# A change to a kernel

A Trainium2 kernel in raw Bass. Each change is traced through the code before it is run; then its result is given, and at the end why.

## The inputs

From the reference program:

~~~python
D_MODEL = 2048
BATCH = 1
SEQ = 256
DEPTH = 1
CHUNK = 64
LN_EPS = 1e-5
D_LRU = 1024
N_LRU_BLOCKS = 8
LRU_BLOCK = D_LRU // N_LRU_BLOCKS
CONV_W = 4
LRU_C = 8.0
N_HEADS = 8
HEAD_DIM = 128
D_ATT = N_HEADS * HEAD_DIM
N_IDX_HEADS = 16
IDX_DIM = 64
TOPK_MAX = 256
Q_BLOCK = 128
ROPE_THETA = 500000.0
ROT_ATT = HEAD_DIM // 4
ROT_IDX = IDX_DIM // 4
D_MIX = D_LRU + D_ATT
IN_SPLITS = (D_LRU, D_LRU, D_ATT, D_ATT, D_ATT, N_IDX_HEADS * IDX_DIM, IDX_DIM, N_IDX_HEADS)
D_IN = sum(IN_SPLITS)
PEER_HEADS = 8
N_KEYS = 128
N_EXPERTS = N_KEYS * N_KEYS
PEER_KEY_DIM = 256
PEER_TOPK = 16
TOK_BLOCK = 128
DEEPNORM_ALPHA = (2.0 * DEPTH) ** 0.25
DEEPNORM_BETA = (8.0 * DEPTH) ** -0.25
kernel_name = "hybrid_rglru_dsa_peer_deepnorm_adaln"
~~~

The reference program's inputs, by name, type and shape:

~~~text
x: float32 [1, 256, 2048]
c: float32 [1, 2048]
positions: int32 [1, 256]
w_ada: float32 [1, 2048, 12288]
b_ada: float32 [1, 12288]
w_in: float32 [1, 2048, 6224]
conv_w: float32 [1, 4, 1024]
conv_b: float32 [1, 1024]
w_rg_a: float32 [1, 8, 128, 128]
b_rg_a: float32 [1, 1024]
w_rg_x: float32 [1, 8, 128, 128]
b_rg_x: float32 [1, 1024]
lru_lambda: float32 [1, 1024]
k_idx_g: float32 [1, 64]
w_out: float32 [1, 2048, 2048]
ln1_g: float32 [1, 2048]
ln1_b: float32 [1, 2048]
w_pq: float32 [1, 2048, 2048]
peer_sub_keys: float32 [1, 8, 2, 128, 128]
peer_u: float32 [1, 16384, 2048]
peer_v: float32 [1, 16384, 2048]
ln2_g: float32 [1, 2048]
ln2_b: float32 [1, 2048]
~~~

## The kernel

This version passes the check below. Parts that the changes do not touch are left out, as marked.

~~~python
from contextlib import ExitStack
import numpy as np
import concourse.bass as bass
from concourse import mybir
ALU = mybir.AluOpType
ACT = mybir.ActivationFunctionType
AX = mybir.AxisListType
F32 = mybir.dt.float32
I32 = mybir.dt.int32
U32 = mybir.dt.uint32
P = 128
SEQ = 256
TB = SEQ // P
D = 2048
KT = D // P
D_LRU = 1024
NLT = D_LRU // P
CONV_W = 4
NH, HD = 8, 128
NI, ID = 16, 64
# ... lines 21 to 34 left out
PIECE_K = 4
NPIECE = KT // PIECE_K
CW = 512
RING = 3
ARING = 4
NGR = 8
NPAIR = 4
LO, HI = 0, 1
SH1, SC1, GT1, SH2, SC2, GT2 = range(6)
# ... lines 44 to 64 stand in the diff
JOBS += [("pq", 0, "act"), ("sc", 0, "act")]
for _c in range(1, 4):
    JOBS += [("pq", _c, "act"), ("sc", _c, "act")]
JOB_AT = {(kind, i): n for n, (kind, i, _) in enumerate(JOBS)}
JOB_ENG = [e for _, _, e in JOBS]
BC_SEEN = [i for k, i, _ in JOBS if k == "bc"]
PAR_C, PAR_BADA = 0, KT
PAR_CW, PAR_CB, PAR_BA, PAR_BX, PAR_LAM = 112, 144, 152, 160, 168
# ... lines 73 to 75 left out
class Steps:
    def __init__(self, eng, sem):
        self.eng, self.sem, self.n = eng, sem, 0
# ... lines 79 to 87 left out
    def seq(self, ins):
        self.mark(ins)
        self.settle()
# ... lines 91 to 95 left out
def build_layer(nc, x, c, positions, w_ada, b_ada, w_in, conv_w, conv_b, w_rg_a, b_rg_a, w_rg_x, b_rg_x,
                lru_lambda, k_idx_g, w_out, ln1_g, ln1_b, w_pq, peer_sub_keys, peer_u, peer_v, ln2_g, ln2_b, out):
    ctx = ExitStack()
    with ctx:
        def sb(name, shape, dt=F32):
            return ctx.enter_context(nc.sbuf_tensor(name, shape, dt))
        def sem(name):
            return ctx.enter_context(nc.semaphore(name))
        arena = sb("arena", [P, 64 * 256])
        ring = arena[:, 0:RING * PIECE_K * CW].rearrange("p (s k n) -> p s k n", s=RING, k=PIECE_K)
        A0 = RING * PIECE_K * CW
        A1 = A0 + ARING * PIECE_K * CW
        aring = arena[:, A0:A1].rearrange("p (s k n) -> p s k n", s=ARING, k=PIECE_K)
        partial = arena[:, A1:A1 + 4 * CW].rearrange("p (a c n) -> p a c n", a=2, c=2)
        gathered = arena[:, :].rearrange("p (s d) -> p s d", s=NGR)
        xres = sb("xres", [P, TB, D])
        uT = sb("uT", [P, KT, SEQ])
# ... lines 113 to 118 left out
        work = [lru[:, 32 + i * D:32 + (i + 1) * D] for i in range(5)]
# ... lines 120 to 126 left out
        BC_GT1, BC_G, BC_B, BC_SC2, BC_SH2 = range(5)
# ... lines 128 to 130 left out
        bc = work + [concatT[:, NLT:KT, :].rearrange("p n t -> p (n t)")]
        subkT = concatT[:, 0:NLT, :].rearrange("p n (a t) -> p (n a) t", a=2)
        sm = sb("sm", [P, 2, 1024])
# ... lines 134 to 139 left out
        stage = small[:, 512:768].rearrange("p (a n) -> p a n", a=2)
        ident = sb("ident", [P, P])
# ... lines 142 to 147 stand in the diff
        mod = sb("mod", [P, 6 * KT])
        pos_i = sb("pos_i", [P, TB], I32)
# ... lines 150 to 157 left out
        st2 = sb("st2", [P, TB, 4, 6])
        mv = sb("mv", [P, TB, 2])
        rstd = sb("rstd", [P, TB])
# ... lines 161 to 185 left out
        def scores_of(u):
            return sm[:, u, :] if u < 2 else work[1][:, 0:1024]
        piece_landed = [sem(f"piece_landed{i}") for i in range(RING)]
# ... lines 189 to 194 stand in the diff
        x_landed = [sem(f"x_landed{i}") for i in range(TB)]
        params_landed = sem("params_landed")
# ... lines 197 to 207 left out
        var_ready = sem("var_ready")
        std_ready = sem("std_ready")
        z_ready = sem("z_ready")
        zt_scaled = sem("zt_scaled")
        sT_ready = sem("sT_ready")
# ... lines 213 to 218 left out
        qk_roped = sem("qk_roped")
# ... lines 220 to 228 left out
        z2_ready = sem("z2_ready")
        u2_ready = sem("u2_ready")
# ... lines 231 to 243 left out
        out_ready = sem("out_ready")
        SRC = {"qi": (w_in, COL_QI), "q": (w_in, COL_Q), "k": (w_in, COL_Q + 1024), "v": (w_in, COL_Q + 2048),
# ... lines 246 to 251 stand in the diff
            eng.wait_ge(psum_full, JOB_AT[name] + 1)
        def await_taken(eng, name):
            n = JOB_AT[name]
            eng.wait_ge(psum_freed[JOB_ENG[n]], JOB_ENG[0:n + 1].count(JOB_ENG[n]))
        block = ctx.enter_context(nc.Block())
        @block.sync
        def _(sp_):
            for b in range(TB):
                sp_.dma_start(xres[:, b, :], x[0, b * P:(b + 1) * P, :]).then_inc(x_landed[b], 16)
            n = 0
# ... lines 262 to 275 stand in the diff
                sp_.dma_start(out[0, b * P:(b + 1) * P, :], xres[:, b, :]).then_inc(out_landed, 16)
            sp_.wait_ge(out_landed, 16 * TB)
        @block.gpsimd
        def _(pool):
# ... lines 280 to 287 stand in the diff
                    ada_landed[n % ARING], 16)
            for n in range(ARING):
# ... lines 290 to 292 left out
            g.memset(ones[:, :], 1.0).then_inc(consts_ready, 1)
# ... lines 294 to 298 left out
                g.memset(freq[:, RA + j:RA + j + 1], f).then_inc(consts_ready, 1)
            steps.settle()
# ... lines 301 to 309 stand in the diff
            for b in range(TB):
                with pool.Fori(0, PH // 2) as r:
                    for par in range(2):
# ... lines 313 to 323 left out
        def _(act):
            s = nc.scalar
            steps = Steps(act, act_step)
            def free(ins):
                ins.then_inc(psum_freed["act"], 1)
            def row(v, n):
                return v.rearrange("l (r p) -> (l r) p", p=P)[0:n]
            act.dma_start(paramA[PAR_C:PAR_C + KT, :], c.rearrange("l (r p) -> (l r) p", p=P)).then_inc(c_landed, 16)
            act.dma_start(paramA[PAR_BADA:PAR_BADA + 96, :], row(b_ada, 96)).then_inc(c_landed, 16)
            act.dma_start(paramB[0:32, :], conv_w[0].rearrange("j (n p) -> (j n) p", p=P)).then_inc(params_landed, 16)
            for i, v in enumerate((conv_b, b_rg_a, b_rg_x, lru_lambda)):
                act.dma_start(paramB[32 + 8 * i:40 + 8 * i, :], row(v, 8)).then_inc(params_landed, 16)
# ... lines 336 to 341 left out
            await_taken(act, ("par", 0))
            s.activation(sT[:, :], parT[:, PAR_C:PAR_C + KT], ACT.Silu).then_inc(sT_ready, 1)
# ... lines 344 to 349 stand in the diff
                free(s.copy(uT[:, 8 * half:8 * half + 8, b * P:(b + 1) * P],
                            bank(("zt", i)).rearrange("p (k t) -> p k t", k=8)))
            act.wait_ge(ang_ready, 1)
            s.activation(sin[:, :, :], ang[:, :, :], ACT.Sin).then_inc(sincos_ready, 1)
            s.activation(cos[:, :, :], ang2[:, :, :], ACT.Sin).then_inc(sincos_ready, 1)
            act.wait_ge(lam_exp, 1)
            s.activation(sp[:, 1, :], sp[:, 0, :], ACT.Exp).then_inc(lam_exp, 1)
            await_job(act, ("kiwi", 0))
            free(s.copy(tok[:, :, T_KI:NT],
                        bank(("kiwi", 0)).rearrange("p (b n) -> p b n", b=TB)[:, :, 0:80]))
            def keep(kind, cc, at):
                await_job(act, (kind, cc))
                free(s.copy(tok[:, :, at + cc * CW:at + (cc + 1) * CW],
                            bank((kind, cc)).rearrange("p (b n) -> p b n", b=TB)))
            for b in range(TB):
                act.wait_ge(var_ready, TB + b + 1)
                s.activation(rstd[:, b:b + 1], rstd[:, b:b + 1], ACT.Sqrt).then_inc(std_ready, 1)
# ... lines 367 to 442 left out
            def broadcast_out(vec, slot):
                for i in range(2):
                    await_job(act, ("bc", (vec, i)))
                    free(s.copy(bc[slot][:, 1024 * i:1024 * (i + 1)], bank(("bc", (vec, i)))))
            act.dma_start(bc[BC_G], ln1_g[0].partition_broadcast(P)).then_inc(ln1_landed, 16)
            act.dma_start(bc[BC_B], ln1_b[0].partition_broadcast(P)).then_inc(ln1_landed, 16)
# ... lines 449 to 451 left out
            broadcast_out(SC2, BC_SC2)
            broadcast_out(SH2, BC_SH2)
            broadcast_out(GT2, BC_GT2)
# ... lines 455 to 465 stand in the diff
                    k = 8 * half + j
                    ins = s.activation(uT[:, k, b * P:(b + 1) * P], bank(("ut", i))[:, j * P:(j + 1) * P], ACT.Identity,
                                       bias=mod[:, SH2 * KT + k:SH2 * KT + k + 1],
                                       scale=mod[:, SC2 * KT + k:SC2 * KT + k + 1])
# ... lines 470 to 475 stand in the diff
                if i == 0:
                    act.wait_ge(z2_ready, TB)
                free(s.copy(qpT[:, 4 * i:4 * i + 4, :], bank(("pq", i)).rearrange("p (h t) -> p h t", h=4)))
                await_job(act, ("sc", i))
                free(s.copy(keyscore[:, :].rearrange("p (b n) -> p b n", b=TB)[:, :, 4 * P * i:4 * P * (i + 1)],
                            bank(("sc", i)).rearrange("p (b n) -> p b n", b=TB)))
                if i == 0:
                    await_taken(act, ("sc", 0))
                    s.copy(flat, keyscore[:, 0:256]).then_inc(stage_ready, 1)
            act.dma_start(bc[BC_G], ln2_g[0].partition_broadcast(P)).then_inc(ln2_landed, 16)
            act.dma_start(bc[BC_B], ln2_b[0].partition_broadcast(P)).then_inc(ln2_landed, 16)
            await_taken(act, ("sc", 3))
            for b in range(TB):
                with act.Fori(0, PH // 2) as r:
                    for par in range(2):
# ... lines 491 to 496 left out
                        s.activation(gel[:, par, :], dots[:, par, :], ACT.Gelu_apprx_tanh).then_inc(gel_ready, 1)
                        act.wait_ge(hk_ready, it + 1)
                        for k in range(PK):
                            act.wait_ge(v_started, it * PK + (k + PK - 8 + 2))
                            s.mul(diag[:, k // 4 % 2, k % 4, :], ident[:, :], hk[:, par, k:k + 1]).then_inc(diag_ready, 1)
            for b in range(TB):
                act.wait_ge(var_ready, 4 * TB + b + 1)
                s.activation(rstd[:, b:b + 1], rstd[:, b:b + 1], ACT.Sqrt).then_inc(std_ready, 1)
        @block.vector
        def _(dve):
            v = nc.vector
            steps = Steps(dve, dve_step)
# ... lines 509 to 515 stand in the diff
                    stats = st
                    for i in range(parts):
                        steps.mark(v.bn_stats(st[:, i, :], src[:, i * (w // parts):(i + 1) * (w // parts)]))
                    steps.settle()
                steps.seq(v.bn_aggr(mv[:, b, :], stats[:, 0:parts, :]))
                v.tensor_scalar(rstd[:, b:b + 1], mv[:, b, 1:2], EPS, None, ALU.add).then_inc(var_ready, 1)
# ... lines 522 to 534 stand in the diff
            C2 = 0.00193500518798828125
            C3 = float(TWO_PI - C1 - C2)
# ... lines 537 to 569 left out
            steps.seq(v.scalar_tensor_tensor(out=sp[:, 5, :], in0=sp[:, 5, :], scalar=2.0, in1=sp[:, 2, :],
                                             op0=ALU.mult, op1=ALU.add))
            steps.mark(v.tensor_scalar(nsp8[:, :], sp[:, 5, :], -8.0, None, ALU.mult))
# ... lines 573 to 616 stand in the diff
                cs = cos[:, :, f0:f0 + half].unsqueeze(2).to_broadcast([P, TB, heads, half])
                sn = sin[:, :, f0:f0 + half].unsqueeze(2).to_broadcast([P, TB, heads, half])
                n = TB * heads * half
# ... lines 620 to 628 left out
            await_taken(dve, ("kiwi", 0))
            for b in range(TB):
                ki = tok[:, b, T_KI:T_KI + ID]
                steps.seq(normalise(b, ki, ki))
                steps.seq(v.tensor_tensor(ki, ki, kig[:, :], ALU.mult))
            steps.seq(rope(T_KI, 1, ID, RI, RA))
# ... lines 635 to 642 stand in the diff
                await_taken(dve, ("xl", i))
                for j in range(CONV_W):
                    for n in range(4 * i, 4 * i + 4):
                        wj = parT[:, PAR_CW + j * NLT + n:PAR_CW + j * NLT + n + 1]
                        if j == 0:
                            ins = v.tensor_scalar(xc[:, n], xlp[:, n, 0:SEQ], wj, parT[:, PAR_CB + n:PAR_CB + n + 1],
                                                  ALU.mult, ALU.add)
                        else:
                            ins = v.scalar_tensor_tensor(out=xc[:, n], in0=xlp[:, n, j:j + SEQ], scalar=wj,
                                                         in1=xc[:, n], op0=ALU.mult, op1=ALU.add)
                        if j < CONV_W - 1:
                            steps.mark(ins)
                        else:
                            ins.then_inc(xc_ready, 1)
# ... lines 657 to 662 stand in the diff
                await_taken(dve, ("lg", i))
                for j in range(n):
# ... lines 665 to 668 left out
                    if h == 0:
                        ins = v.tensor_scalar(score[:, b, 0:keys], rl, wcol, None, ALU.mult)
                    else:
                        ins = v.scalar_tensor_tensor(out=score[:, b, 0:keys], in0=rl, scalar=wcol,
                                                     in1=score[:, b, 0:keys], op0=ALU.mult, op1=ALU.add)
                    if j == n - 1:
                        ins.then_inc(relu_used, 1)
# ... lines 676 to 684 left out
                    steps.seq(v.max(m8[:, :], score[:, b, 0:keys]))
                    steps.seq(v.match_replace(score[:, b, 0:keys], m8[:, :], score[:, b, 0:keys], TAKEN))
# ... lines 687 to 694 stand in the diff
            dve.wait_ge(decay_ready, NLT)
            steps.seq(v.tensor_tensor(ig[:, :, :], rg[:, :, :], rg[:, :, :], ALU.mult))
            v.scalar_tensor_tensor(out=th[:, :, :], in0=ig[:, :, :], scalar=1.0, in1=th[:, :, :], op0=ALU.add,
                                   op1=ALU.mult).then_inc(pow_ready, 1)
            dve.wait_ge(sqrt_ready, 1)
            steps.seq(v.tensor_tensor(xc[:, :, :], xc[:, :, :], th[:, :, :], ALU.mult))
            for n in range(NLT):
# ... lines 702 to 719 stand in the diff
                sc = scores_of(u).rearrange("p (h k) -> p h k", h=n)
                mx = amax[:, 8 * u:8 * u + n]
                free(v.scalar_tensor_tensor(out=sc, in0=bank(("at", u)).rearrange("p (h k) -> p h k", h=n),
# ... lines 723 to 725 left out
                await_taken(dve, ("at", u))
# ... lines 727 to 735 left out
            for u in range(len(UNITS)):
# ... lines 737 to 744 stand in the diff
                    if n:
                        await_job(dve, ("bc", BC_SEEN[n - 1]))
                    j = vec * KT + 8 * i
# ... lines 748 to 751 left out
            await_job(dve, ("pt", 1))
            diagonals(GT1)
            def residual(cc):
                await_job(dve, ("wo", cc))
# ... lines 756 to 759 left out
                await_taken(dve, ("wo", cc))
                steps.seq(v.scalar_tensor_tensor(out=xres[:, :, sl], in0=xres[:, :, sl], scalar=ALPHA, in1=tmp,
                                                 op0=ALU.mult, op1=ALU.add))
                for b in range(TB):
# ... lines 764 to 774 stand in the diff
            residual(3)
# ... lines 776 to 784 stand in the diff
            for b in range(TB):
                await_job(dve, ("ut", 2 * b + 1))
                dve.wait_ge(z2_ready, b + 1)
                steps.seq(v.tensor_tensor(u2[:, b, :], u2[:, b, :], bc[BC_SC2], ALU.mult))
                v.tensor_tensor(u2[:, b, :], u2[:, b, :], bc[BC_SH2], ALU.add).then_inc(u2_ready, 1)
            dve.wait_ge(u2_ready, TB)
# ... lines 791 to 829 left out
            for b in range(TB):
                steps.restart()
                with dve.Fori(0, PH // 2) as r:
                    for par in range(2):
                        it = r * 2 + (PH * b + par)
                        route(it, par)
                        for k in range(PK):
                            dve.wait_ge(row_landed[k % NGR], it * 64 + 16 * (k // NGR + 1))
                            v.scalar_tensor_tensor(out=gathered[:, k % NGR, :], in0=gathered[:, k % NGR, :], scalar=1.0,
                                                   in1=u2[:, b, :], op0=ALU.mult, op1=ALU.mult,
                                                   accum_out=dots[:, par, k:k + 1]).then_inc(slot_free[k % NGR], 1)
                        dve.wait_ge(gexp_ready, it + 1)
                        v.reciprocal(gsum[:, par:par + 1], gsum[:, par:par + 1]).then_inc(dots_done, 1)
                        dve.wait_ge(dots_done, it + 1)
                        dve.wait_ge(gel_ready, it + 1)
                        v.scalar_tensor_tensor(out=hk[:, par, :], in0=gexp[:, par, :], scalar=gsum[:, par:par + 1],
                                               in1=gel[:, par, :], op0=ALU.mult, op1=ALU.mult).then_inc(hk_ready, 1)
                    steps.restart()
            await_taken(dve, ("bc", (GT2, 1)))
            dve.wait_ge(ln2_landed, 32)
            for b in range(TB):
                dve.wait_ge(y_ready, b + 1)
                y = ps[:, 2 * b:2 * b + 2, :].rearrange("p a n -> p (a n)")
# ... lines 853 to 868 stand in the diff
                last.then_inc(psum_full, 1)
            def start_job(name):
                n = JOB_AT[name]
                if n >= NPAIR:
                    await_taken(pe, (JOBS[n - NPAIR][0], JOBS[n - NPAIR][1]))
                return bank(name)
            def stream(name, step):
# ... lines 876 to 884 stand in the diff
                def step(out_, k, w):
                    for b in range(TB):
                        last = t.matmul(out_[:, b * CW:(b + 1) * CW], act_T[:, k, b * P:(b + 1) * P], w,
                                        start=(k == 0), stop=(k == KT - 1))
                    return last
                return step
            def channel_step(out_, k, w):
                for j in range(4):
                    last = t.matmul(out_[:, j * SEQ:(j + 1) * SEQ], w[:, j * P:(j + 1) * P], uT[:, k, :],
                                    start=(k == 0 and j % 2 == 0), stop=(k == KT - 1), skip_group_check=True)
                return last
            def transposes(name, tiles, rows=P):
                out_ = start_job(name)
                for j, tile_ in enumerate(tiles):
                    n = tile_.shape[0]
                    last = t.transpose(out_[:, j * P:j * P + n], tile_, ident[0:n, 0:n])
                last.then_inc(psum_full, 1)
# ... lines 902 to 905 left out
            pe.wait_ge(c_landed, 32)
# ... lines 907 to 918 stand in the diff
            for b in range(TB):
                for k in range(KT):
                    last = t.matmul(out_[:, b * CW:b * CW + 80], uT[:, k, b * P:(b + 1) * P], w_tail[:, k, :],
                                    start=(k == 0), stop=(k == KT - 1))
# ... lines 923 to 935 stand in the diff
                out_ = start_job(("lg", i))
                for j in range(n):
# ... lines 938 to 940 left out
                    last = t.matmul(out_[:, o:o + keys], qiT[p0:p0 + ID, h // 2, b * P:(b + 1) * P],
# ... lines 942 to 947 stand in the diff
                out_ = start_job(("gate", i))
                pe.wait_ge(xc_ready, 2 * i + 2)
                for j in range(2):
                    for w in range(2):
                        o = (2 * j + w) * SEQ
                        last = t.matmul(out_[:, o:o + SEQ], gate_w[:, w, 2 * i + j, :], xc[:, 2 * i + j, :],
# ... lines 954 to 968 stand in the diff
                    token_transposes((kind, i), col, i)
            for u, (b, h0, n, keys) in enumerate(UNITS):
                out_ = start_job(("at", u))
                await_taken(pe, ("kt", 1))
                for j in range(n):
                    last = t.matmul(out_[:, j * keys:(j + 1) * keys], qT[:, h0 + j, b * P:(b + 1) * P],
# ... lines 975 to 981 stand in the diff
                pe.wait_ge(prob_ready, u + 1)
                transposes(("pt", u), [scores_of(u)[:, j * P:(j + 1) * P] for j in range(8)])
            def attend(u):
                b, h0, n, keys = UNITS[u]
                out_ = start_job(("pv", u))
                await_taken(pe, ("pt", u))
                await_taken(pe, ("v", 1))
                for j in range(n):
                    for i in range(keys // P):
                        last = t.matmul(out_[:, j * P:(j + 1) * P],
# ... lines 992 to 1001 left out
            def broadcast(vec):
                for i in range(2):
                    out_ = start_job(("bc", (vec, i)))
                    pe.wait_ge(diag_built, BC_SEEN.index((vec, i)) + 1)
                    for u in range(2):
                        last = t.matmul(out_[:, u * 512:(u + 1) * 512], ones[:, :],
                                        diag[:, u].rearrange("p k n -> p (k n)"), start=True, stop=True)
                    last.then_inc(psum_full, 1)
            broadcast(GT1)
# ... lines 1011 to 1020 stand in the diff
            broadcast(GT2)
# ... lines 1022 to 1024 left out
            for i in range(4):
                b, half = i // 2, i % 2
                pe.wait_ge(z2_ready, b + 1)
                transposes(("ut", i), [u2[:, b, (8 * half + k) * P:(8 * half + k + 1) * P] for k in range(8)])
            await_taken(pe, ("ut", 3))
            for c4 in range(4):
                stream(("pq", c4), channel_step)
                out_ = start_job(("sc", c4))
                await_taken(pe, ("pq", c4))
                for b in range(TB):
                    for j in range(4):
                        hp = 4 * c4 + j
                        last = t.matmul(out_[:, (4 * b + j) * P:(4 * b + j + 1) * P], qpT[:, hp, b * P:(b + 1) * P],
# ... lines 1038 to 1041 left out
            for b in range(TB):
                y = ps[:, 2 * b:2 * b + 2, :].rearrange("p a n -> p (a n)")
                for j in range(4):
                    last = t.matmul(y[:, j * 512:(j + 1) * 512], ones[:, :], zeros, start=True, stop=False,
# ... lines 1046 to 1079 left out
~~~

## The check

Each version is built for the chip and then run in the instruction-level simulator with its race detector on. The run must end, and the outputs must be finite and agree with the reference within bounds. A version can fail by a data race, a semaphore race, a deadlock, NaN or inf, wrong values, a read of memory that it has not written, or a refusal by the build. The simulator fills memory that was never written with NaN and refuses most reads of bytes that still belong to an earlier tile.

## Change 1, to the kernel above

~~~diff
--- before.py
+++ after.py
@@ -44,21 +44,29 @@
 CHUNKS = [(w, c) for w, n in (("qi", 2), ("xl", 2), ("gl", 2), ("q", 2), ("k", 2), ("v", 2), ("wo", 4), ("pq", 4))
           for c in range(n)]
 ADA = [(g, half) for g in (SH1, SC1, GT1, SC2, SH2, GT2) for half in range(2)]
+ADA_PE = 1
+PAIR_PIECES = 2 * NPIECE
+_dve = [(i, n) for i in range(len(ADA)) if i != ADA_PE for n in range(PAIR_PIECES)]
+ADA_PIECES = []
+for _n in range(PAIR_PIECES):
+    ADA_PIECES += _dve[3 * _n:3 * _n + 3] + [(ADA_PE, _n)]
+ADA_PIECES += _dve[3 * PAIR_PIECES:]
+ADA_POS = {piece: n for n, piece in enumerate(ADA_PIECES)}
 JOBS = [("par", 0, "dve"), ("par", 1, "dve")]
-JOBS += [("zt", i, "act") for i in range(4)]
+JOBS += [("row", 0, "act")] + [("zt", i, "act") for i in range(4)]
 JOBS += [("ada", i, "dve") for i in range(4)]
-JOBS += [("kiwi", 0, "act"), ("qi", 0, "act"), ("qi", 1, "act"), ("xl", 0, "act")]
-JOBS += [("kit", 0, "dve"), ("qit", 0, "act"), ("qit", 1, "act"), ("xl", 1, "act")]
+JOBS += [("kiwi", 0, "act"), ("qi", 0, "act"), ("qi", 1, "act"), ("ada", 4, "dve"), ("xl", 0, "act")]
+JOBS += [("kit", 0, "dve"), ("qit", 0, "act"), ("qit", 1, "act"), ("ada", 5, "dve"), ("xl", 1, "act"), ("ada", 6, "dve")]
 JOBS += [("lg", i, "act") for i in range(6)]
-JOBS += [("gl", 0, "act"), ("gl", 1, "act")] + [("gate", i, "act") for i in range(4)]
-JOBS += [("q", 0, "act"), ("ada", 4, "dve"), ("ada", 5, "dve"), ("q", 1, "act"), ("k", 0, "act")]
-JOBS += [("ada", 6, "dve"), ("ada", 7, "dve"), ("k", 1, "act"), ("v", 0, "act"), ("ada", 8, "dve")]
+JOBS += [("gl", 0, "act"), ("ada", 7, "dve"), ("gl", 1, "act")] + [("gate", i, "act") for i in range(4)]
+JOBS += [("q", 0, "act"), ("ada", 8, "dve"), ("q", 1, "act"), ("ada", 9, "dve"), ("k", 0, "act"), ("ada", 10, "dve")]
+JOBS += [("k", 1, "act"), ("v", 0, "act"), ("ada", 11, "dve")]
 JOBS += [("qt", 0, "act"), ("qt", 1, "act"), ("kt", 0, "act"), ("kt", 1, "act")]
-JOBS += [("at", 0, "dve"), ("at", 1, "dve"), ("at", 2, "dve"), ("v", 1, "act"), ("ada", 9, "dve")]
+JOBS += [("at", 0, "dve"), ("at", 1, "dve"), ("at", 2, "dve"), ("v", 1, "act")]
 JOBS += [("pt", 0, "act"), ("pt", 1, "act"), ("pv", 0, "act"), ("pt", 2, "act"), ("pv", 1, "act"), ("pv", 2, "act")]
 JOBS += [("bc", (GT1, i), "act") for i in range(2)]
-JOBS += [("wo", 0, "dve"), ("ada", 10, "dve"), ("bc", (SC2, 0), "act"), ("bc", (SC2, 1), "act")]
-JOBS += [("wo", 1, "dve"), ("ada", 11, "dve"), ("bc", (SH2, 0), "act"), ("bc", (SH2, 1), "act")]
+JOBS += [("wo", 0, "dve"), ("bc", (SC2, 0), "act"), ("bc", (SC2, 1), "act")]
+JOBS += [("wo", 1, "dve"), ("bc", (SH2, 0), "act"), ("bc", (SH2, 1), "act")]
 JOBS += [("wo", 2, "dve"), ("wo", 3, "dve"), ("bc", (GT2, 0), "act"), ("bc", (GT2, 1), "act")]
 JOBS += [("skt", 0, "act"), ("skt", 1, "act")]
 JOBS += [("ut", i, "act") for i in range(4)]
@@ -142,6 +150,8 @@
         ones = sb("ones", [P, P])
         diag = sm[:, :, 512:1024].rearrange("p u (k n) -> p u k n", k=4)
         zeros = sm[:, 0, 0:512]
+        ada_row = partial[0:1, 1].rearrange("p c n -> p (c n)")
+        late = [w.rearrange("p (k n) -> p k n", k=PIECE_K) for w in work[2:5]]
         paramA, paramB = sm[:, 0, 0:P], sm[:, 1, 0:P]
         parT = sb("parT", [P, NPAR])
         sT = sb("sT", [P, KT])
@@ -189,6 +199,8 @@
         pieces_used = sem("pieces_used")
         ada_landed = [sem(f"ada_landed{i}") for i in range(ARING)]
         ada_summed = sem("ada_summed")
+        ada_multiplied = sem("ada_multiplied")
+        late_landed = [sem(f"late_landed{i}") for i in range(RING)]
         c_landed = sem("c_landed")
         psum_full = sem("psum_full")
         psum_freed = {"act": sem("psum_freed_by_act"), "dve": sem("psum_freed_by_dve")}
@@ -246,6 +258,25 @@
                "xl": (w_in, 0), "gl": (w_in, D_LRU), "wo": (w_out, 0), "pq": (w_pq, 0)}
         u_rows = peer_u[0]
         v_rows = peer_v[0]
+        LATE = (len(CHUNKS) - 4) * NPIECE + RING
+        def piece_place(n):
+            if n < LATE:
+                return ring[:, n % RING], piece_landed[n % RING], n // RING + 1
+            n -= LATE
+            return late[n % RING], late_landed[n % RING], n // RING + 1
+        def await_piece_used(eng, n):
+            if n % NPIECE == NPIECE - 1:
+                await_job(eng, CHUNKS[n // NPIECE])
+            else:
+                eng.wait_ge(pieces_used, n - n // NPIECE + 1)
+        def await_ada_used(eng, n):
+            on_pe = [i == ADA_PE for i, _ in ADA_PIECES[0:n + 1]]
+            if on_pe[n] and on_pe.count(True) == PAIR_PIECES:
+                await_job(eng, ("row", 0))
+            elif on_pe[n]:
+                eng.wait_ge(ada_multiplied, on_pe.count(True))
+            else:
+                eng.wait_ge(ada_summed, on_pe.count(False))
         def bank(name):
             return ps[:, JOB_AT[name] % NPAIR, :]
         def await_job(eng, name):
@@ -262,14 +293,15 @@
             for kind, col in CHUNKS:
                 w, c0 = SRC[kind]
                 for q in range(NPIECE):
-                    old = n - RING
-                    if old >= 0 and old % NPIECE == NPIECE - 1:
-                        await_job(sp_, CHUNKS[old // NPIECE])
-                    elif old >= 0:
-                        sp_.wait_ge(pieces_used, old - old // NPIECE + 1)
+                    if n == LATE:
+                        sp_.wait_ge(z2_ready, TB)
+                    elif LATE < n < LATE + RING:
+                        sp_.wait_ge(u2_ready, TB)
+                    elif n >= RING:
+                        await_piece_used(sp_, n - RING)
+                    place, landed, _ = piece_place(n)
                     src = w[0, q * PIECE_K * P:(q + 1) * PIECE_K * P, c0 + col * CW:c0 + (col + 1) * CW]
-                    sp_.dma_start(ring[:, n % RING], src.rearrange("(k p) n -> p k n", p=P)).then_inc(
-                        piece_landed[n % RING], 16)
+                    sp_.dma_start(place, src.rearrange("(k p) n -> p k n", p=P)).then_inc(landed, 16)
                     n += 1
             for b in range(TB):
                 sp_.wait_ge(out_ready, b + 1)
@@ -280,8 +312,9 @@
             g = nc.gpsimd
             def load_ada(n):
                 if n >= ARING:
-                    pool.wait_ge(ada_summed, n - ARING + 1)
-                (grp, half), cc, q = ADA[n // 8], n // 4 % 2, n % 4
+                    await_ada_used(pool, n - ARING)
+                i, m = ADA_PIECES[n]
+                (grp, half), cc, q = ADA[i], m // NPIECE, m % NPIECE
                 c0 = grp * D + (2 * half + cc) * CW
                 src = w_ada[0, q * PIECE_K * P:(q + 1) * PIECE_K * P, c0:c0 + CW]
                 g.dma_start(aring[:, n % ARING], src.rearrange("(k p) n -> p k n", p=P)).then_inc(
@@ -301,9 +334,9 @@
             g.affine_select(out=ident[:, :], in_=ident[:, :], compare_op=ALU.not_equal, fill=1.0, base=0,
                             pattern=[[-1, P]], channel_multiplier=1).then_inc(consts_ready, 1)
             g.iota(iota_i[:, :], pattern=[[1, PK]], base=0, channel_multiplier=0).then_inc(consts_ready, 1)
-            for n in range(ARING, 8 * len(ADA)):
+            for n in range(ARING, len(ADA_PIECES)):
                 load_ada(n)
-            await_job(pool, ("pq", 3))
+            await_piece_used(pool, LATE - 1)
             await_job(pool, ("ada", 11))
             for slot in slot_free:
                 pool.sem_inc(slot, 1)
@@ -344,6 +377,8 @@
             for b in range(TB):
                 act.wait_ge(var_ready, b + 1)
                 s.activation(rstd[:, b:b + 1], rstd[:, b:b + 1], ACT.Sqrt).then_inc(std_ready, 1)
+            await_job(act, ("row", 0))
+            free(s.copy(ada_row, bank(("row", 0))[0:1, :]))
             for i in range(4):
                 b, half = i // 2, i % 2
                 await_job(act, ("zt", i))
@@ -455,11 +490,10 @@
             for i in range(2):
                 await_job(act, ("skt", i))
                 free(s.copy(subkT[:, 8 * i:8 * i + 8, :], bank(("skt", i)).rearrange("p (n t) -> p n t", n=8)))
-            for b in range(TB):
-                for i in range(2):
-                    act.wait_ge(var_ready, 2 * TB + 2 * b + i + 1)
-                    s.activation(rstd[:, b:b + 1], rstd[:, b:b + 1], ACT.Sqrt).then_inc(std_ready, 1)
-            for i in range(4):
+            def deviation(b, i):
+                act.wait_ge(var_ready, 2 * TB + 2 * b + i + 1)
+                s.activation(rstd[:, b:b + 1], rstd[:, b:b + 1], ACT.Sqrt).then_inc(std_ready, 1)
+            def modulated(i):
                 b, half = i // 2, i % 2
                 await_job(act, ("ut", i))
                 for j in range(8):
@@ -470,6 +504,14 @@
                     if j < 7:
                         steps.mark(ins)
                 free(ins)
+            deviation(0, 0)
+            deviation(0, 1)
+            deviation(1, 0)
+            modulated(0)
+            modulated(1)
+            deviation(1, 1)
+            modulated(2)
+            modulated(3)
             flat = stage[:, :, :].rearrange("p a n -> p (a n)")
             for i in range(4):
                 await_job(act, ("pq", i))
@@ -509,7 +551,7 @@
             norms = [0]
             def free(ins):
                 ins.then_inc(psum_freed["dve"], 1)
-            def normalise(b, dst, src, stats=None):
+            def normalise(b, dst, src, stats=None, gain=None, offset=None):
                 w = src.shape[-1]
                 parts = max(1, w // 512)
                 if stats is None:
@@ -522,13 +564,61 @@
                 norms[0] += 1
                 dve.wait_ge(std_ready, norms[0])
                 steps.seq(v.reciprocal(rstd[:, b:b + 1], rstd[:, b:b + 1]))
+                if gain is not None:
+                    steps.seq(v.scalar_tensor_tensor(out=dst, in0=src, scalar=mv[:, b, 0:1], in1=gain,
+                                                     op0=ALU.subtract, op1=ALU.mult))
+                    return v.scalar_tensor_tensor(out=dst, in0=dst, scalar=rstd[:, b:b + 1], in1=offset,
+                                                  op0=ALU.mult, op1=ALU.add)
                 return v.tensor_scalar(dst, src, mv[:, b, 0:1], rstd[:, b:b + 1], ALU.subtract, ALU.mult)
-            for i, (c0, n) in enumerate(((0, 112), (112, 64))):
+            def channel_params(i, c0, n):
                 await_job(dve, ("par", i))
                 free(v.tensor_copy(parT[:, c0:c0 + n], bank(("par", i))[:, 0:n]))
+            def ada_sums(i):
+                dve.wait_ge(sT_ready, 1)
+                if i >= 2:
+                    await_job(dve, ("ada", i - 2))
+                for cc in range(2):
+                    acc = partial[:, i % 2, cc, :]
+                    for k in range(KT):
+                        n = ADA_POS[i, cc * NPIECE + k // PIECE_K]
+                        w = aring[:, n % ARING, k % PIECE_K, :]
+                        if k % PIECE_K == 0:
+                            dve.wait_ge(ada_landed[n % ARING], 16 * (n // ARING + 1))
+                        if k == 0:
+                            ins = v.tensor_scalar(acc, w, sT[:, k:k + 1], None, ALU.mult)
+                        else:
+                            ins = v.scalar_tensor_tensor(out=acc, in0=w, scalar=sT[:, k:k + 1], in1=acc,
+                                                         op0=ALU.mult, op1=ALU.add)
+                        if k % PIECE_K == PIECE_K - 1:
+                            ins.then_inc(ada_summed, 1)
+                            await_ada_used(dve, n)
+                        else:
+                            steps.seq(ins)
+            def ada_out(i):
+                group, half = ADA[i]
+                j = group * KT + 8 * half
+                await_job(dve, ("ada", i))
+                free(v.scalar_tensor_tensor(out=mod[:, j:j + 8], in0=bank(("ada", i))[:, 0:8],
+                                            scalar=0.0 if group in (SH1, SH2) else 1.0,
+                                            in1=parT[:, PAR_BADA + j:PAR_BADA + j + 8], op0=ALU.add, op1=ALU.add))
+                await_taken(dve, ("ada", i))
+            channel_params(0, 0, 112)
+            ada_sums(0)
+            channel_params(1, 112, 64)
             for b in range(TB):
                 dve.wait_ge(x_landed[b], 16)
                 normalise(b, z[:, b, :], xres[:, b, :]).then_inc(z_ready, 1)
+            ada_sums(2)
+            await_taken(dve, ("par", 0))
+            ada_out(0)
+            ada_out(1)
+            ada_sums(3)
+            ada_out(2)
+            ada_out(3)
+            await_taken(dve, ("zt", 3))
+            for k in range(KT):
+                v.tensor_scalar(uT[:, k, :], uT[:, k, :], mod[:, SC1 * KT + k:SC1 * KT + k + 1],
+                                mod[:, SH1 * KT + k:SH1 * KT + k + 1], ALU.mult, ALU.add).then_inc(zt_scaled, 1)
             await_taken(dve, ("par", 1))
             TWO_PI = 2.0 * np.pi
             C1 = 6.28125
@@ -573,44 +663,6 @@
             steps.mark(v.tensor_scalar(psp8[:, :], sp[:, 5, :], 8.0, None, ALU.mult))
             steps.mark(v.memset(xlp[:, :, 0:3], 0.0))
             steps.settle()
-            def ada_sums(i):
-                dve.wait_ge(sT_ready, 1)
-                if i >= 2:
-                    await_job(dve, ("ada", i - 2))
-                for cc in range(2):
-                    acc = partial[:, i % 2, cc, :]
-                    for k in range(KT):
-                        n = (2 * i + cc) * NPIECE + k // PIECE_K
-                        w = aring[:, n % ARING, k % PIECE_K, :]
-                        if k % PIECE_K == 0:
-                            dve.wait_ge(ada_landed[n % ARING], 16 * (n // ARING + 1))
-                        if k == 0:
-                            ins = v.tensor_scalar(acc, w, sT[:, k:k + 1], None, ALU.mult)
-                        else:
-                            ins = v.scalar_tensor_tensor(out=acc, in0=w, scalar=sT[:, k:k + 1], in1=acc,
-                                                         op0=ALU.mult, op1=ALU.add)
-                        if k % PIECE_K == PIECE_K - 1:
-                            ins.then_inc(ada_summed, 1)
-                            dve.wait_ge(ada_summed, n + 1)
-                        else:
-                            steps.seq(ins)
-            def ada_out(i):
-                group, half = ADA[i]
-                j = group * KT + 8 * half
-                await_job(dve, ("ada", i))
-                free(v.scalar_tensor_tensor(out=mod[:, j:j + 8], in0=bank(("ada", i))[:, 0:8],
-                                            scalar=0.0 if group in (SH1, SH2) else 1.0,
-                                            in1=parT[:, PAR_BADA + j:PAR_BADA + j + 8], op0=ALU.add, op1=ALU.add))
-                await_taken(dve, ("ada", i))
-            ada_sums(0)
-            for i in range(1, 4):
-                ada_sums(i)
-                ada_out(i - 1)
-            ada_out(3)
-            await_taken(dve, ("zt", 3))
-            for k in range(KT):
-                v.tensor_scalar(uT[:, k, :], uT[:, k, :], mod[:, SC1 * KT + k:SC1 * KT + k + 1],
-                                mod[:, SH1 * KT + k:SH1 * KT + k + 1], ALU.mult, ALU.add).then_inc(zt_scaled, 1)
             def rope(col, heads, width, half, f0):
                 xs = tok[:, :, col:col + heads * width].rearrange("p b (h w) -> p b h w", h=heads)
                 x1, x2 = xs[:, :, :, 0:half], xs[:, :, :, half:2 * half]
@@ -635,8 +687,12 @@
             for i in range(2):
                 v.tensor_copy(kd[:, :, ID * i:ID * (i + 1)], tok[:, :, T_KI:T_KI + ID]).then_inc(kd_ready, 1)
             steps.seq(v.tensor_scalar(tok[:, :, T_WI:T_WI + NI], tok[:, :, T_WI:T_WI + NI], NI ** -0.5, None, ALU.mult))
+            ada_sums(4)
+            ada_sums(5)
             await_taken(dve, ("qi", 1))
             rope(T_QI, NI, ID, RI, RA).then_inc(qi_roped, 1)
+            ada_out(4)
+            ada_sums(6)
             await_job(dve, ("kit", 0))
             free(v.tensor_copy(kdT, bank(("kit", 0))[:, 0:SEQ]))
             def conv(i):
@@ -657,6 +713,9 @@
                     if j < CONV_W - 1:
                         steps.settle()
             conv(0)
+            ada_out(5)
+            ada_sums(7)
+            ada_out(6)
             conv(1)
             seen = 0
             for i, (b, h0, n, keys) in enumerate(LG_UNITS):
@@ -687,8 +746,8 @@
             for b in range(TB):
                 keys = (b + 1) * P
                 steps.seq(v.tensor_scalar(score[:, b, 0:keys], score[:, b, 0:keys], TAKEN / 2, NEG, ALU.is_gt, ALU.mult))
-            ada_sums(4)
-            ada_sums(5)
+            ada_sums(8)
+            ada_out(7)
             dve.wait_ge(xc_ready, NLT)
             await_taken(dve, ("gate", 3))
             steps.seq(v.tensor_tensor(xc[:, :, :], xc[:, :, :], ig[:, :, :], ALU.mult))
@@ -702,18 +761,15 @@
                 steps.mark(v.tensor_tensor_scan(ig[:, n], rg[:, n], xc[:, n], 0.0, ALU.mult, ALU.add))
             steps.settle()
             v.tensor_tensor(concatT[:, 0:NLT, :], ig[:, :, :], concatT[:, 0:NLT, :], ALU.mult).then_inc(lru_done, 1)
-            ada_out(4)
-            ada_out(5)
-            ada_sums(6)
-            ada_sums(7)
-            ada_sums(8)
-            ada_out(6)
-            ada_out(7)
+            ada_out(8)
+            ada_sums(9)
+            ada_sums(10)
+            ada_out(9)
+            ada_sums(11)
+            ada_out(10)
             await_taken(dve, ("k", 1))
             rope(T_Q, 2 * NH, HD, RA, 0).then_inc(qk_roped, 1)
-            dve.wait_ge(qk_roped, 1)
-            ada_sums(9)
-            ada_out(8)
+            ada_out(11)
             def attention_scores(u):
                 b, h0, n, keys = UNITS[u]
                 await_job(dve, ("at", u))
@@ -737,8 +793,6 @@
                 attention_scores(u)
             for u in range(len(UNITS)):
                 probabilities(u)
-            ada_sums(10)
-            ada_out(9)
             def diagonals(vec):
                 for i in range(2):
                     n = BC_SEEN.index((vec, i))
@@ -764,11 +818,8 @@
                     steps.mark(v.bn_stats(st2[:, b, cc, :], xres[:, b, sl]))
             await_taken(dve, ("bc", (GT1, 1)))
             residual(0)
-            ada_sums(11)
-            ada_out(10)
             diagonals(SC2)
             residual(1)
-            ada_out(11)
             diagonals(SH2)
             residual(2)
             diagonals(GT2)
@@ -776,9 +827,7 @@
             steps.settle()
             dve.wait_ge(ln1_landed, 32)
             for b in range(TB):
-                steps.seq(normalise(b, xres[:, b, :], xres[:, b, :], st2[:, b]))
-                steps.seq(v.tensor_tensor(xres[:, b, :], xres[:, b, :], bc[BC_G], ALU.mult))
-                steps.seq(v.tensor_tensor(xres[:, b, :], xres[:, b, :], bc[BC_B], ALU.add))
+                steps.seq(normalise(b, xres[:, b, :], xres[:, b, :], st2[:, b], bc[BC_G], bc[BC_B]))
                 normalise(b, u2[:, b, :], xres[:, b, :]).then_inc(z2_ready, 1)
             v.memset(zeros, 0.0).then_inc(peer_zeros, 1)
             await_taken(dve, ("bc", (SH2, 1)))
@@ -853,16 +902,14 @@
                 steps.seq(v.tensor_tensor(u2[:, b, :], y, bc[BC_GT2], ALU.mult))
                 steps.seq(v.scalar_tensor_tensor(out=xres[:, b, :], in0=xres[:, b, :], scalar=ALPHA, in1=u2[:, b, :],
                                                  op0=ALU.mult, op1=ALU.add))
-                steps.seq(normalise(b, xres[:, b, :], xres[:, b, :]))
-                steps.seq(v.tensor_tensor(xres[:, b, :], xres[:, b, :], bc[BC_G], ALU.mult))
-                v.tensor_tensor(xres[:, b, :], xres[:, b, :], bc[BC_B], ALU.add).then_inc(out_ready, 1)
+                normalise(b, xres[:, b, :], xres[:, b, :], gain=bc[BC_G], offset=bc[BC_B]).then_inc(out_ready, 1)
         @block.tensor
         def _(pe):
             t = nc.tensor
             piece = [0]
             def ada_total(i):
                 out_ = start_job(("ada", i))
-                pe.wait_ge(ada_summed, 2 * NPIECE * (i + 1))
+                await_ada_used(pe, ADA_POS[i, PAIR_PIECES - 1])
                 for j in range(8):
                     last = t.matmul(out_[:, j:j + 1], partial[:, i % 2, j // 4, j % 4 * P:(j % 4 + 1) * P],
                                     ones[:, 0:1], start=True, stop=True)
@@ -876,9 +923,10 @@
                 out_ = start_job(name)
                 for q in range(NPIECE):
                     n = piece[0]
-                    pe.wait_ge(piece_landed[n % RING], 16 * (n // RING + 1))
+                    place, landed, count = piece_place(n)
+                    pe.wait_ge(landed, 16 * count)
                     for kk in range(PIECE_K):
-                        last = step(out_, q * PIECE_K + kk, ring[:, n % RING, kk, :])
+                        last = step(out_, q * PIECE_K + kk, place[:, kk, :])
                     last.then_inc(psum_full if q == NPIECE - 1 else pieces_used, 1)
                     piece[0] += 1
             def token_step(act_T):
@@ -907,12 +955,30 @@
             transposes(("par", 0), [paramA[0:112, :]])
             pe.wait_ge(params_landed, 16 * 5)
             transposes(("par", 1), [paramB[0:64, :]])
+            out_ = start_job(("row", 0))
+            pe.wait_ge(sT_ready, 1)
+            for m in range(PAIR_PIECES):
+                n = ADA_POS[ADA_PE, m]
+                pe.wait_ge(ada_landed[n % ARING], 16 * (n // ARING + 1))
+                for kk in range(PIECE_K):
+                    k = m % NPIECE * PIECE_K + kk
+                    last = t.matmul(out_[0:1, m // NPIECE * CW:(m // NPIECE + 1) * CW], sT[:, k:k + 1],
+                                    aring[:, n % ARING, kk, :], start=(k == 0), stop=(k == KT - 1))
+                last.then_inc(ada_multiplied if m < PAIR_PIECES - 1 else psum_full, 1)
             for i in range(4):
                 b, half = i // 2, i % 2
                 pe.wait_ge(z_ready, b + 1)
                 transposes(("zt", i), [z[:, b, (8 * half + k) * P:(8 * half + k + 1) * P] for k in range(8)])
             for i in range(4):
-                ada_total(i)
+                if i != ADA_PE:
+                    ada_total(i)
+                else:
+                    out_ = start_job(("ada", i))
+                    await_taken(pe, ("row", 0))
+                    for j in range(8):
+                        last = t.matmul(out_[:, j:j + 1], ada_row[:, j * P:(j + 1) * P], ones[0:1, 0:1],
+                                        start=True, stop=True)
+                    last.then_inc(psum_full, 1)
             pe.wait_ge(zt_scaled, KT)
             pe.wait_ge(tail_landed, 16)
             out_ = start_job(("kiwi", 0))
@@ -923,13 +989,16 @@
             last.then_inc(psum_full, 1)
             stream(("qi", 0), token_step(uT))
             stream(("qi", 1), token_step(uT))
+            ada_total(4)
             stream(("xl", 0), channel_step)
             pe.wait_ge(kd_ready, 2)
             transposes(("kit", 0), [kd[:, b, :] for b in range(TB)])
             pe.wait_ge(qi_roped, 1)
             token_transposes(("qit", 0), T_QI, 0)
             token_transposes(("qit", 1), T_QI, 1)
+            ada_total(5)
             stream(("xl", 1), channel_step)
+            ada_total(6)
             await_taken(pe, ("kit", 0))
             await_taken(pe, ("qit", 1))
             for i, (b, h0, n, keys) in enumerate(LG_UNITS):
@@ -942,6 +1011,7 @@
                                     kdT[p0:p0 + ID, 0:keys], start=True, stop=True)
                 last.then_inc(psum_full, 1)
             stream(("gl", 0), channel_step)
+            ada_total(7)
             stream(("gl", 1), channel_step)
             pe.wait_ge(gates_landed, 32)
             for i in range(4):
@@ -954,15 +1024,14 @@
                                         start=True, stop=True)
                 last.then_inc(psum_full, 1)
             stream(("q", 0), token_step(uT))
-            ada_total(4)
-            ada_total(5)
+            ada_total(8)
             stream(("q", 1), token_step(uT))
+            ada_total(9)
             stream(("k", 0), token_step(uT))
-            ada_total(6)
-            ada_total(7)
+            ada_total(10)
             stream(("k", 1), token_step(uT))
             stream(("v", 0), token_step(uT))
-            ada_total(8)
+            ada_total(11)
             pe.wait_ge(qk_roped, 1)
             for kind, col in (("qt", T_Q), ("kt", T_K)):
                 for i in range(2):
@@ -975,7 +1044,6 @@
                                     kT[:, h0 + j, 0:keys], start=True, stop=True)
                 last.then_inc(psum_full, 1)
             stream(("v", 1), token_step(uT))
-            ada_total(9)
             def turn(u):
                 if u == 2:
                     await_job(pe, ("pv", 0))
@@ -1011,10 +1079,8 @@
             pe.wait_ge(lru_done, 1)
             await_taken(pe, ("pv", 2))
             stream(("wo", 0), token_step(concatT))
-            ada_total(10)
             broadcast(SC2)
             stream(("wo", 1), token_step(concatT))
-            ada_total(11)
             broadcast(SH2)
             stream(("wo", 2), token_step(concatT))
             stream(("wo", 3), token_step(concatT))
~~~

### Trace

1. Hunks in order.
 - Job table: adds `ADA_PE`, `ADA_PIECES`, `ADA_POS`, job `("row", 0, "act")`; moves the `ada` jobs earlier.
 - Buffers: `ada_row` is partition 0 of `partial[:, 1]`; `late` views `work[2:5]`.
 - Semaphores: `ada_multiplied`, `late_landed`.
 - Helpers: `LATE`, `piece_place`, `await_piece_used`, `await_ada_used`.
 - Sync: late weight pieces go to `late`, gated by `z2_ready`, `u2_ready`.
 - Pool: `load_ada` follows `ADA_PIECES` and waits by `await_ada_used`.
 - Scalar: copies `row` to `ada_row`; reorders `deviation` and `modulated`.
 - Vector: `normalise` gains a fused gain and offset; `ada_sums` and `ada_out` move; there is no `ada_sums(1)`.
 - Tensor: `row` job by matmul, `ada` 1 from `ada_row`, moved `ada_total` calls, ring access through `piece_place`.

2. The piece order. `_dve` lists `(i, n)` for i = 0, 2, 3, 4, ... with eight pieces each. Index 0 to 7 is i=0, 8 to 15 is i=2, 16 to 23 is i=3. The loop places `_dve[3 * _n:3 * _n + 3] + [(ADA_PE, _n)]`, so for `_n` = 0 positions 0, 1, 2 are (0,0), (0,1), (0,2) and position 3 is (1,0). For `_n` = 2 positions 8, 9, 10 are `_dve[6..8]` = (0,6), (0,7), (2,0), and position 11 is (1,2). For `_n` = 3 positions 12 to 14 are (2,1), (2,2), (2,3), and 15 is (1,3). For `_n` = 7 positions 28 to 30 are (3,5), (3,6), (3,7), and 31 is (1,7). With `ARING = 4` the PE pieces always sit in slot 3 of the first 32. Total 8 + 88 = 96, matching the old 8 * 12.

3. Do the counts in `await_ada_used` name the right increments? For position 10, `on_pe[0:11]` holds two True (3, 7) and nine False, so the wait is `ada_summed` >= 9. The Vector engine's ninth increment is the end of piece (2,0), so the count is right. For position 3 the wait is `ada_multiplied` >= 1, met by m=0. For position 31 all eight are counted, and the last matmul increments `psum_full`, so `await_job(eng, ("row", 0))` is the matching form. Each semaphore has one incrementing engine. The counting closes.

4. The `row` operands. `sT[:, k:k + 1]` is [128, 1] stationary, moving is `aring[:, n % ARING, kk, :]` of 512 columns, output `out_[0:1, ...CW]` is 512 fp32, one 2 KiB bank. m 0 to 3 fill the first bank with k 0 to 15, m 4 to 7 the second, with `start=(k == 0)` opening each. `sT` is covered by `pe.wait_ge(sT_ready, 1)`. The form is legal.

5. Buffer `ada_row`. The Scalar engine writes partition 0 of `partial[:, 1]` after `row` is full. The next writer of that half is `ada_sums(3)`, which waits `await_job(dve, ("ada", 1))`, after the PE has read `ada_row`. Nothing earlier touches `partial[:, 1]`, since `ada_sums(1)` is gone. No overlap.

6. Question: can the in-order loader supply all eight PE pieces before the Vector engine needs something the PE delivers only after `row`? The job list now begins par 0, par 1, row (n=2), zt 0 to 3 (n=3 to 6), ada 0 (n=7). The tensor program follows that order: the `row` loop, then zt transposes, then `ada_total(0)`.
 Vector order is `channel_params(0, 0, 112)`, `ada_sums(0)`, `channel_params(1, ...)`, the two `normalise` calls, then `ada_sums(2)`.
 The first lines of the last are `if i >= 2:` and `await_job(dve, ("ada", i - 2))`, here `("ada", 0)`, that is `psum_full` >= 8.

7. Run the loader. Positions 0 to 3 load without a wait. Load 4 waits for position 0, (0,0), `ada_summed` >= 1: met by `ada_sums(0)`. Load 7 waits for position 3, `ada_multiplied` >= 1: met by m=0. Load 8 waits for position 4, (0,3); load 9 for (0,4); load 10 for (0,5); load 11 for m=1. Load 12 waits for position 8, (0,6); load 13 for position 9, (0,7), `ada_summed` >= 8. All come from `ada_sums(0)`.
 Load 14 waits for position 10, which is (2,0), `ada_summed` >= 9. Only `ada_sums(2)` gives the ninth increment, and it has not passed its entry wait.

8. The tensor side at that moment. m=0, 1, 2 use positions 3, 7, 11, all loaded. m=3 is position 15: the wait is `ada_landed[3]` >= 16 * (15 // 4 + 1) = 64. Load 15 stands after load 14 in the Pool program (`for n in range(ARING, len(ADA_PIECES)): load_ada(n)`), and load 14's wait stands on the Pool queue. So `ada_landed[3]` stays at 48.
 `psum_full` stays at 2 from par 0 and par 1, because `row` increments it only at m=7.

9. The cycle: Vector waits for `psum_full` >= 8, which needs `row` finished; the tensor queue waits for piece 15; Pool waits for `ada_summed` >= 9, which needs Vector past its wait. Can anything else break it? `psum_full` is incremented on PE jobs, which run in program order, and `ada_summed` only in `ada_sums`. Scalar waits for `row` before its copy and frees nothing that helps. Raising no other semaphore loads piece 15. Among the left-out lines beside the loader are some that set constants through `consts_ready`; the printed loader and waits hold the cycle by themselves. The hang is present on every schedule.

10. Would a different fault be met before it? The earlier moved code: `ada_sums(0)` waits `sT_ready`, which Scalar raises after `await_taken(act, ("par", 0))`, freed by `channel_params(0, ...)` ahead of it. `channel_params(1)` reads par 1, which PE produces before `row`. `normalise` for `z` uses `var_ready` 1 and 2 against Scalar's first two Sqrt steps, which stand before its new wait on `row`. Nothing here races or blocks.

11. Remaining places, briefly. `late` pieces: (24 - ... ) is not needed in full; CHUNKS has 20 entries, so `LATE` = 16 * 4 + 3 = 67, and positions 67 to 69 land after `z2_ready` or `u2_ready`. `deviation` order (0,0), (0,1), (1,0), (1,1) matches the Vector's `normalise` order, with `modulated(0)` needing only `z2_ready` >= 1. The fused `normalise` computes (x - mean) * gain, then * rstd + offset, the same value. These lie far past the stop.

12. Weighing: one fault, certain on every schedule, reached in the first stage of the kernel. The forecast is that the run stops with Vector at `await_job(dve, ("ada", 0))`, PE at the fourth piece of `row`, and Pool at load 14.

Verdict before the run: it deadlocks (chance of passing: 2 in 100).

### Result

The version deadlocked.

~~~text
DeadlockException: Deadlock detected!
simulate(): machine quiescent with 52 timeline(s) still parked — deadlock:
  core 0 I-1131: parked on SemWait { wait: SyncWait { sync_type: semaphore, id: 114, ant_name: Some("psum_full"), wait_mode: sem_ge_imm, wait_value: Some(3), wait_reg: None }, receive_overhead_ns: 8 }
  core 0 I-1822: parked on SemWait { wait: SyncWait { sync_type: semaphore, id: 114, ant_name: Some("psum_full"), wait_mode: sem_ge_imm, wait_value: Some(8), wait_reg: None }, receive_overhead_ns: 11 }
  core 0 I-274: parked on SemWait { wait: SyncWait { sync_type: semaphore, id: 108, ant_name: Some("ada_summed"), wait_mode: sem_ge_imm, wait_value: Some(9), wait_reg: None }, receive_overhead_ns: 8 }
[cut]
~~~

## Trying a fix

Step 9 found it: I-1822 (`psum_full` >= 8) is Vector's entry wait in `ada_sums(2)`, I-274 (`ada_summed` >= 9) is Pool's load 14. I-1131 (`psum_full` >= 3) fits Scalar's wait for `row`. The rest is cut. The repair tried here is to load all `ADA_PE` pieces without consuming (2,0).

~~~diff
--- before.py
+++ after.py
@@ -50,6 +50,6 @@
 ADA_PIECES = []
 for _n in range(PAIR_PIECES):
-    ADA_PIECES += _dve[3 * _n:3 * _n + 3] + [(ADA_PE, _n)]
-ADA_PIECES += _dve[3 * PAIR_PIECES:]
+    ADA_PIECES += _dve[_n:_n + 1] + [(ADA_PE, _n)]
+ADA_PIECES += _dve[PAIR_PIECES:]
 ADA_POS = {piece: n for n, piece in enumerate(ADA_PIECES)}
 JOBS = [("par", 0, "dve"), ("par", 1, "dve")]
~~~

Positions 0 to 15 now alternate pair 0 and pair 1. Load 15 waits only for position 11, so `row` finishes without `ada_sums(2)`, whose pieces start at 16. The list still holds 96 pieces, and every count derives from it. Load 19 waits for `row`, which needs nothing later from Vector. Later job turns appear to close by program order. The remaining risk is a hidden race in the late buffers or the moved work among left-out lines. Chance of passing: 82 in 100.

The patched version passed the check.

The run confirms that the deadlock is gone and that the check finds no other fault behind it; no chip ran it. The order change is the whole patch and cures the cycle. It gives up the planned spread of pair 1's pieces among those of pairs 2 and 3. The forecast's "Load 15 waits only for position 11" is false for the queue: load 14, ahead of it, waits for position 10, now (0,5).

## Why change 1 failed

The rule comes from the code: a shared in-order loader must not wait on a use that, through another engine's job order, follows a job still needing a later load. Before the change Vector consumed every piece in load order, so its entry wait on an earlier pair was safe. A chip would hang as well: the Trainium skill on debugging hangs names unsatisfiable semaphore waits as a cause.

The trace in hindsight. The forecast was right, by the real cause. Steps 7 and 8 decided it, and their counts hold when recounted. Step 6's value of 8 and step 9's cycle agree with the message, which settles the question of step 6.

Step 11 is false in "needing only `z2_ready` >= 1": `("ut", 0)` also passes `start_job`, which awaits the taking of `("bc", (GT2, 0))`, four jobs earlier. It does not touch the outcome. Two slips of wording are as harmless: the first line of `ada_sums` is `dve.wait_ge(sT_ready, 1)`, which step 6 passes over and which is already met there, and the "All" of step 7 cannot include load 11, whose wait m=1 on the PE answers. Step 9 says what left-out lines beside the loader do, which cannot be checked here; as it says itself, the printed loader and waits bear the cycle. The failing run did not reach the late weight pieces; the patched version ran through them and passed.

To carry over. When one in-order loader feeds two engines, take each load's reuse wait and check that the use it needs does not follow, through another engine's job order, a job that still needs a later load. Repeat it for the later pairs, since removing the first cycle can leave a second.
